# A change to a kernel

A Trainium2 kernel in Tile for eight cores. Each change is traced through the code before it is run; then its result is given, and at the end why.

## The inputs

From the reference program:

~~~python
D_MODEL = 2048
BATCH = 1
SEQ = 256
DEPTH = 2
HEAD_DIM = 128
D_MIX = D_MODEL
A_VDIM = 2 * HEAD_DIM
A_HEADS = (D_MIX // 2) // A_VDIM
B_HEADS = (D_MIX // 4) // HEAD_DIM
C_HEADS = (D_MIX // 4) // HEAD_DIM
IDX_HEADS = 16
IDX_DIM = 128
D_FF = 4 * D_MODEL
N_BUCKETS = 32
MAX_DISTANCE = 128
N_BIAS_HEADS = A_HEADS + C_HEADS
TOPK_CAP = 256
Q_BLOCK = 128
ALPHA = (2 * DEPTH) ** 0.25
INIT_BETA = (8 * DEPTH) ** -0.25
LN_EPS = 1e-5
RMS_EPS = 1e-5
NEG_INF = -1e30
SPLIT_SIZES = [
    A_HEADS * 2 * HEAD_DIM,
    A_HEADS * 2 * HEAD_DIM,
    A_HEADS * A_VDIM,
    B_HEADS * HEAD_DIM,
    B_HEADS * HEAD_DIM,
    B_HEADS * HEAD_DIM,
    C_HEADS * HEAD_DIM,
    C_HEADS * HEAD_DIM,
    C_HEADS * HEAD_DIM,
    IDX_HEADS * IDX_DIM,
    IDX_DIM,
    IDX_HEADS,
]
N_IN = sum(SPLIT_SIZES)
SPLIT_POINTS = [int(v) for v in np.cumsum(SPLIT_SIZES)[:-1]]
kernel_name = 'hybrid_diff_stickbreak_dsa_deepnorm'
_drawn_inputs = setup_float32
def setup_float32(seed: int = 0) -> dict:
    key = jax.random.key(0)
    ks = jax.random.split(key, 16)
    f32 = jnp.float32
    x = jax.random.normal(ks[0], (BATCH, SEQ, D_MODEL), f32)
    w_in = jax.random.normal(ks[1], (DEPTH, D_MODEL, N_IN), f32) * D_MODEL ** -0.5
    w_out = jax.random.normal(ks[2], (DEPTH, D_MIX, D_MODEL), f32) * (D_MIX ** -0.5 * INIT_BETA)
    lam_vecs = jax.random.normal(ks[3], (DEPTH, 4, HEAD_DIM), f32) * 0.1
    a_norm_g = 1.0 + 0.02 * jax.random.normal(ks[4], (DEPTH, A_VDIM), f32)
    b_norm_g = 1.0 + 0.02 * jax.random.normal(ks[5], (DEPTH, B_HEADS * HEAD_DIM), f32)
    c_norm_g = 1.0 + 0.02 * jax.random.normal(ks[6], (DEPTH, C_HEADS * HEAD_DIM), f32)
    idx_k_norm_g = 1.0 + 0.02 * jax.random.normal(ks[7], (DEPTH, IDX_DIM), f32)
    idx_k_norm_b = 0.02 * jax.random.normal(ks[8], (DEPTH, IDX_DIM), f32)
    ln1_g = 1.0 + 0.02 * jax.random.normal(ks[9], (DEPTH, D_MODEL), f32)
    ln1_b = 0.02 * jax.random.normal(ks[10], (DEPTH, D_MODEL), f32)
    w_up = jax.random.normal(ks[11], (DEPTH, D_MODEL, D_FF), f32) * D_MODEL ** -0.5
    w_down = jax.random.normal(ks[12], (DEPTH, D_FF, D_MODEL), f32) * (D_FF ** -0.5 * INIT_BETA)
    ln2_g = 1.0 + 0.02 * jax.random.normal(ks[13], (DEPTH, D_MODEL), f32)
    ln2_b = 0.02 * jax.random.normal(ks[14], (DEPTH, D_MODEL), f32)
    rel_bias = 0.2 * jax.random.normal(ks[15], (N_BUCKETS, N_BIAS_HEADS), f32)
    return {'x': x, 'w_in': w_in, 'w_out': w_out, 'lam_vecs': lam_vecs,
            'a_norm_g': a_norm_g, 'b_norm_g': b_norm_g, 'c_norm_g': c_norm_g,
            'idx_k_norm_g': idx_k_norm_g, 'idx_k_norm_b': idx_k_norm_b,
            'ln1_g': ln1_g, 'ln1_b': ln1_b, 'w_up': w_up, 'w_down': w_down,
            'ln2_g': ln2_g, 'ln2_b': ln2_b, 'rel_bias': rel_bias}
def setup_float32(seed=0):
    import zlib
    import numpy as np
    out = dict(_drawn_inputs(seed))
    spreads = {}
    factors = {'a_norm_g': 7.092, 'b_norm_g': 7.67, 'c_norm_g': 6.163, 'idx_k_norm_b': 2.836}
    for name, (base, spread) in spreads.items():
        noise = np.random.default_rng([zlib.crc32(name.encode()), seed]).standard_normal(out[name].shape)
        drawn = base * np.exp(spread * noise) if base else spread * noise
        out[name] = __import__('jax').numpy.asarray(drawn.astype(out[name].dtype))
    for name, factor in factors.items():
        out[name] = (out[name] * factor).astype(out[name].dtype)
    return out
def setup_inputs():
    return {k: jnp.asarray(v).astype(jnp.bfloat16) for k, v in setup_float32(0).items()}
~~~

## The kernel

This version passes the check below. Parts that the changes do not touch are left out, as marked.

~~~python
import math
import numpy as np
import ml_dtypes
from concourse import mybir
import concourse.bass as bass
A = mybir.AluOpType
AF = mybir.ActivationFunctionType
BF = mybir.dt.bfloat16
F32 = mybir.dt.float32
X = mybir.AxisListType.X
RG = [list(range(8))]
ALPHA = 4.0 ** 0.25
NEG = -1e30
MARK = -3e38
DEPTH = 3
# ... lines 16 to 26 stand in the diff
    nf = np.maximum(n, 1).astype(np.float32)
    large = 16 + (np.log(nf / np.float32(16)) / np.float32(math.log(8)) * np.float32(16)).astype(np.int32)
    return np.where(n < 16, n, np.minimum(large, 31))
def _consts():
    bf = ml_dtypes.bfloat16
# ... lines 32 to 39 stand in the diff
        first[c, :, 128:132] = [fa, fb, fc, 0.0 if fb else NEG]
        so = rest[c, :, 0:128]
        for h in range(8):
            for t in range(16):
                so[16 * c + t, h * 16 + t] = 1
# ... lines 45 to 62 stand in the diff
    pid = nc.partition_id()
    C = {k: nc.inline_tensor(v, name="c_" + k) for k, v in _consts().items()}
    sc_attn = 128.0 ** -0.5
    sc_idx = 16 ** -0.5 * 128 ** -0.5
    from contextlib import ExitStack
    with ExitStack() as st:
        cp = st.enter_context(tc.tile_pool(name="const", bufs=1))
# ... lines 70 to 72 left out
        sp = st.enter_context(tc.tile_pool(name="small", bufs=1))
        pm = st.enter_context(tc.tile_pool(name="pm", bufs=3, space=bass.MemoryType.PSUM))
        pa = st.enter_context(tc.tile_pool(name="pa", bufs=3, space=bass.MemoryType.PSUM))
        pq = st.enter_context(tc.tile_pool(name="pq", bufs=2, space=bass.MemoryType.PSUM))
        dp = st.enter_context(tc.tile_pool(name="dram", bufs=1, space=bass.MemoryType.DRAM))
        def exchange(dst, src, pat, mode="repeat", stream=None):
            with tc.collective(replica_groups=RG, shared_outs=[dst], sems=1, stream=stream) as cc:
                (recv,) = cc.sems
                inc = cc.remote_dma_broadcast_einops(dst, src, remote_sem=recv, **{mode: pat})
                cc.wait_inc(recv, inc, acquire=[dst])
        def pbig(name, shape, dt=F32):
            return pm.tile(shape, dt, name="P" + name, tag="m")
        def psm(name, shape, dt=F32):
            return pa.tile(shape, dt, name="P" + name, tag="a")
        nc.scalar.preload_act_table_set("natural_log_exp_and_others")
        wq = []
        def wdma(out, in_):
            i = nc.sync.dma_start(out=out, in_=in_)
            if len(wq) >= 7 + DEPTH:
                tc.add_manual_dep(i.ins, wq[-DEPTH].ins.name, mybir.DependencyInfo(mybir.DependencyClass.Sync, mybir.DependencyReason.DATA), reason="pace weight loads")
            wq.append(i)
        first = cp.tile([128, 132], BF, name="first")
        nc.sync.dma_start(out=first[:], in_=C["first"][bass.ds(pid * 128, 128), :])
        ident_b = first[:, 0:128]
# ... lines 97 to 100 left out
        def load_x(b):
            for h in range(2):
                nc.sync.dma_start(out=xn[b][:, h * 1024:h * 1024 + 1024], in_=ins["x"][0, 128 * b:128 * b + 128, h * 1024:h * 1024 + 1024])
        load_x(0)
        W = [dict(), dict()]
# ... lines 106 to 113 left out
        lim = {"iq": 8192 - 256, "k": 5632 - 256, "q": 5120 - 256, "v": 6144 - 256}
        def load_win(l, name):
            t = wp.tile([128, 16, 256], BF, name=f"w{name}{l}", tag="w")
            o = nc.s_assert_within(offs[name], 0, lim[name])
            for q4 in range(4):
                wdma(
                    out=t[:, 4 * q4:4 * q4 + 4, :],
                    in_=ins["w_in"][l, 512 * q4:512 * q4 + 512, bass.ds(o, 256)].rearrange("(k p) n -> p k n", p=128))
            W[l][name] = t
        def load_ikw(l):
            t = wk.tile([128, 16, 144], BF, name=f"wikw{l}", tag="wik")
            for q4 in range(2):
                wdma(
                    out=t[:, 8 * q4:8 * q4 + 8, :],
                    in_=ins["w_in"][l, 1024 * q4:1024 * q4 + 1024, 8192:8336].rearrange("(k p) n -> p k n", p=128))
            W[l]["ikw"] = t
        def load_rest(l):
# ... lines 131 to 138 stand in the diff
                t = wp.tile([128, 16, 256], BF, name=f"wu{l}{c}", tag="w")
                for q4 in range(4):
                    wdma(
                        out=t[:, 4 * q4:4 * q4 + 4, :],
                        in_=ins["w_up"][l, 512 * q4:512 * q4 + 512, 256 * c:256 * c + 256].rearrange("(k p) n -> p k n", p=128))
                W[l]["up"].append(t)
            W[l]["dn"] = []
            for c in range(4):
                t = wp.tile([128, 8, 512], BF, name=f"wd{l}{c}", tag="w")
                for q4 in range(4):
                    wdma(
# ... lines 150 to 185 stand in the diff
        nc.gpsimd.tensor_copy(ident_f[:], ident_b)
        iai = cp.tile([128, 3, 128], BF, name="iai")
        nc.gpsimd.tensor_copy(iai[:, 0, :], ident_b)
        nc.gpsimd.tensor_copy(iai[:, 2, :], ident_b)
        nc.gpsimd.tensor_scalar(iai[:, 1, :], ident_b, flags[:, 0:1], None, A.mult)
        fci = cp.tile([128, 128], BF, name="fci")
        nc.gpsimd.tensor_scalar(fci[:], ident_b, flags[:, 2:3], None, A.mult)
        nfa = cp.tile([128, 1], F32, name="nfa")
        nc.gpsimd.tensor_scalar(nfa[:], flags[:, 0:1], -0.5, None, A.mult)
        onesb = cp.tile([128, 128], BF, name="onesb")
# ... lines 196 to 217 stand in the diff
                for i in (1, 2):
# ... lines 219 to 225 stand in the diff
            nc.vector.reduce_sum(ls[:], lpr[:], axis=X)
            nc.scalar.activation(ls[:], ls[:], AF.Exp)
            for l in range(2):
                nc.vector.tensor_tensor(cvec[:, l, 0:1], flags[:, 0:1], flags[:, 2:3], A.add)
# ... lines 230 to 235 stand in the diff
            vsb = cp.tile([8, 512], BF, name="vsb")
            nc.vector.tensor_copy(vsb[:], vps[:])
            vdr = dp.tile([8, 512], BF, name="vdr")
            nc.sync.dma_start(out=vdr[:], in_=vsb[:])
            row0 = pid - c6 * 2 + (pid + 1) // 8
            tf = ap.tile([128, 2, 256], BF, name="tf", tag="hd1", bufs=1)
            for i in range(2):
                r = nc.s_assert_within(row0 + c6 * i, 0, 7)
                v = vdr[bass.ds(r, 1), 0:383]
                src = bass.AP(tensor=v.tensor, offset=v.offset, ap=[[1, 128], [1, 256]])
                nc.sync.dma_start(out=tf[:, i, :], in_=src)
            yield
            bp = psm("setup_bias_bp_", [128, 512])
# ... lines 249 to 258 stand in the diff
        def x_in(b):
            t = ap.tile([128, 16, 128], BF, name=f"xT{b}", tag=f"xT{b}", bufs=1)
            for g in range(4):
                ps = pbig("x_in_ps_", [128, 4, 128], BF)
                for i in range(4):
                    nc.tensor.transpose(ps[:, i, :], xn[b][:, (4 * g + i) * 128:(4 * g + i + 1) * 128], ident_b)
                if g % 2:
                    nc.vector.tensor_copy(t[:, 4 * g:4 * g + 4, :], ps[:])
# ... lines 267 to 276 stand in the diff
        KV = [[None, None], [None, None]]
        KI = [[None, None], [None, None]]
        S = [dict(), dict()]
        def proj_idx(l, b):
            s = S[b]
            w = W[l]
# ... lines 283 to 289 stand in the diff
                nc.scalar.copy(iqs[:, :, h * 16:h * 16 + 16], ps[:, h, :].rearrange("p (s t) -> p s t", s=8))
            iqr = ap.tile([128, 8, 32], F32, name=f"iqr{b}", tag=f"iqr{b}", bufs=1)
            exchange(iqr[:], iqs[:], "R P S F -> S P R F", "rearrange", stream=f"iq{b}")
            s["iqr"] = iqr
# ... lines 294 to 300 stand in the diff
            nc.vector.bn_aggr(bag[:], bst[:])
            rs = sp.tile([128, 1], F32, name="rs", tag="rs", bufs=2)
            rsqrt(rs[:], bag[:, 1:2])
            kn = sp.tile([128, 128], F32, name="kn", tag="kn", bufs=2)
            nc.vector.tensor_scalar(kn[:], ps[:, 0:128], bag[:, 0:1], rs[:], A.subtract, A.mult)
            iw = sp.tile([128, 16], F32, name="iw", tag="iw", bufs=2)
            nc.scalar.mul(iw[:], ps[:, 128:144], sc_idx)
            yield
            kt = psm(f"proj_idx_kt{l}{b}_", [128, 128])
            nc.tensor.transpose(kt[:], kn[:], ident_f[:])
            ki = ap.tile([128, 128], F32, name=f"ki{b}", tag=f"ki{b}", bufs=2)
            nc.vector.tensor_scalar(ki[:], kt[:], par[:, 12 + l:13 + l], par[:, 14 + l:15 + l], A.mult, A.add)
            KI[l][b] = ki
            wps = psm(f"proj_idx_wps{l}{b}_", [128, 16])
            nc.tensor.matmul(wps[:], lhsT=selown, rhs=iw[:], start=True, stop=True)
            wm = sp.tile([128, 2, 8], F32, name="wm", tag="wm", bufs=2)
            nc.vector.tensor_tensor(wm[:].rearrange("p a b -> p (a b)"), wps[:], hmask, A.mult)
            w4 = sp.tile([128, 2], F32, name="w4", tag="w4", bufs=2)
            nc.vector.reduce_sum(w4[:], wm[:], axis=X)
            s["w4"] = w4
            yield
        def proj_kqv(l, b):
            s = S[b]
            w = W[l]
            for nm in ("k", "q"):
# ... lines 326 to 332 stand in the diff
                s[nm] = t
# ... lines 334 to 340 stand in the diff
            KV[l][b] = (s["k"], s["v"])
            yield
        def idx_score(l, b):
            s = S[b]
            KE = 128 * (b + 1)
            ra = []
            for g in range(2):
                ps = psm(f"idx_score_ps{l}{b}_", [128, KE])
# ... lines 349 to 352 left out
                r = sp.tile([128, KE], F32, name="relu", tag=f"relu{b}{g}", bufs=1)
                nc.vector.tensor_scalar(r[:], ps[:], 0.0, s["w4"][:, g:g + 1], A.max, A.mult)
                ra.append(r)
            yield
            ps = psm(f"idx_score_ps{l}{b}_", [16, KE])
# ... lines 358 to 367 left out
            mr = sp.tile([128, KE], BF, name="mr", tag=f"mr{b}", bufs=1)
# ... lines 369 to 402 left out
        def attn(l, b):
            s = S[b]
            KE = 128 * (b + 1)
# ... lines 406 to 422 left out
            for i in range(2):
                nc.vector.reciprocal(rc[:, i:i + 1], sm[:, i:i + 1])
                nc.vector.tensor_scalar(pb[:, i, :], ex[:, i, :], rc[:, i:i + 1], cvec[:, l, i:i + 1], A.mult, A.mult)
            yield
            R = psm(f"attn_R{l}{b}_", [128, nk, 2, 128])
            nc.tensor.matmul(R[:].rearrange("p a s q -> p (a s q)"), lhsT=ident_b, rhs=s["stick"][:], start=True, stop=False)
            for i in range(2):
                for kb in range(nk):
                    nc.tensor.matmul(R[:, kb], lhsT=pb[:, i, kb * 128:kb * 128 + 128], rhs=iai[:, i:i + 2, :], start=False, stop=i == 1 and kb == nk - 1)
            rs = sp.tile([128, nk, 2, 128], BF, name="rs_", tag=f"rs_{b}", bufs=1)
            for kb in range(nk):
                if kb == 0:
                    nc.vector.tensor_copy(rs[:, kb], R[:, kb])
                else:
                    nc.scalar.copy(rs[:, kb], R[:, kb])
            yield
            oT = psm(f"attn_oT{l}{b}_", [128, 2, 128])
            for i in range(2):
                for kb in range(nk):
                    nc.tensor.matmul(oT[:, i, :], lhsT=KV[l][kb][1][:, i * 128:i * 128 + 128], rhs=rs[:, kb, i, :],
# ... lines 443 to 533 stand in the diff
            hd = ap.tile([128, 8, 128], BF, name=f"hd{b}", tag=f"hd{b}", bufs=1)
            for half in range(2):
                ps = pbig(f"ffn_up_ps{l}{b}_", [128, 4, 128])
                for i in range(4):
# ... lines 538 to 544 stand in the diff
                rl = sp.tile([128, 4, 128], F32, name="rl", tag="rl", bufs=2)
                nc.scalar.activation(rl[:], ps[:], AF.Relu)
                nc.vector.tensor_tensor(hd[:, half * 4:half * 4 + 4, :], rl[:], rl[:], A.mult)
                if half:
                    s["hd"] = hd
                yield
# ... lines 551 to 621 stand in the diff
                        load_ikw(1)
# ... lines 623 to 633 stand in the diff
                if ll < 0:
                    continue
                key = (name, ll)
                if key not in G:
                    G[key] = MK[name[0]](ll, int(name[1]))
# ... lines 639 to 649 stand in the diff
~~~

## The check

Each version is built for the chip and then run in the instruction-level simulator with its race detector on. The run must end, and the outputs must be finite and agree with the reference within bounds. A version can fail by a data race, a semaphore race, a deadlock, NaN or inf, wrong values, a read of memory that it has not written, or a refusal by the build. The simulator fills memory that was never written with NaN and refuses most reads of bytes that still belong to an earlier tile. Tile gives a tile its slot at its first write; tiles of one tag take their slots in the order in which the code first writes them, while other ready work may be reordered; a deadlock over slots is found when the kernel is built. The race detector takes semaphore waits and drains, with what follows from them, as order. Queue order serves between TensorE's matmuls and transposes, except in the row-tile case below; on another engine it does not order a compute instruction's write after an earlier compute instruction's read, whatever the distance. It also counts as data races, when nothing orders them, two engines on one PSUM bank and 32-partition quadrant, reads included; two matmuls from different row tiles of one tiling mode into one bank and quadrant; and two Pool instructions in which different Q7 cores both read or both write the same 16 partitions, the cores being counted from each operand's start partition. A wait on an engine's compute instruction covers its earlier compute instructions. Most reads of SBUF or PSUM bytes last written under another tensor's name are refused, padding included.

## Change 1, to the kernel above

~~~diff
--- before.py
+++ after.py
@@ -16,11 +16,9 @@
 def input_shard_spec():
     M = ("core_a", "core_b", "hbm")
     return {
-        "w_out": (None, None, M),
+        "w_out": (None, M, None),
         "w_up": (None, None, M),
         "w_down": (None, M, None),
-        "ln1_g": (None, M), "ln1_b": (None, M),
-        "ln2_g": (None, M), "ln2_b": (None, M),
     }
 def _rel_bucket(n):
     n = np.maximum(n, 0)
@@ -32,8 +30,8 @@
     k = np.arange(128)
     eye = np.eye(128, dtype=np.float32)
     first = np.zeros((8, 128, 132), np.float32)
-    rest = np.zeros((8, 128, 544), np.float32)
-    cm = np.zeros((8, 16, 256), np.float32)
+    rest = np.zeros((8, 128, 672), np.float32)
+    cm = np.zeros((8, 16, 384), np.float32)
     for c in range(8):
         first[c, :, 0:128] = eye
         fa, fb, fc = float(c < 4), float(c in (4, 5)), float(c >= 6)
@@ -45,18 +43,20 @@
                 rest[c, h * 16 + t, 128 + t] = 1
                 rest[c, h * 16 + t, [144 + h, 152 + h]] = 1
         rest[c, :, 160:288] = -(k[:, None] >= k[None, :]).astype(np.float32)
-        rest[c, :, 288:416] = eye[::-1]
-        rest[c, :, 416:544] = np.where(k[None, :] > k[:, None], 0, NEG)
+        rest[c, :, 288:416] = (k[:, None] % 16 == k[None, :] % 16) / 8.0
+        rest[c, :, 416:544] = eye[::-1]
+        rest[c, :, 544:672] = np.where(k[None, :] > k[:, None], 0, NEG)
+        cm[c, 0:8, 256:384] = (k[None, :] // 16 == np.arange(8)[:, None])
         q = 128 + 16 * c + np.arange(16)
-        cm[c] = np.where(np.arange(256)[None, :] <= q[:, None], 0, NEG)
+        cm[c, :, 0:256] = np.where(np.arange(256)[None, :] <= q[:, None], 0, NEG)
     n = np.arange(512)
     oh = np.zeros((33, 512), np.float32)
     bk = _rel_bucket(255 - n)
     for i in range(256):
         oh[bk[i], i] = 1
     oh[32, 256:] = 1
-    return {"first": first.reshape(1024, 132).astype(bf), "rest": rest.reshape(1024, 544).astype(bf),
-            "cmask": cm.reshape(128, 256).astype(bf), "oh": oh.astype(bf)}
+    return {"first": first.reshape(1024, 132).astype(bf), "rest": rest.reshape(1024, 672).astype(bf),
+            "cmask": cm.reshape(128, 384).astype(bf), "oh": oh.astype(bf)}
 def kernel(tc, ins, outs):
     nc = tc.nc
     out = outs[0]
@@ -131,8 +131,8 @@
             t = wp.tile([128, 16, 256], BF, name=f"wo{l}", tag="w")
             for q4 in range(4):
                 wdma(
-                    out=t[:, 4 * q4:4 * q4 + 4, :],
-                    in_=ins["w_out"][l, 512 * q4:512 * q4 + 512, :].rearrange("(k p) n -> p k n", p=128))
+                    out=t[:].rearrange("p a b -> p (a b)").rearrange("p (k n) -> p k n", k=2)[:, :, 512 * q4:512 * q4 + 512],
+                    in_=ins["w_out"][l, :, 512 * q4:512 * q4 + 512].rearrange("(k p) n -> p k n", p=128))
             W[l]["wo"] = t
             W[l]["up"] = []
             for c in range(4):
@@ -150,36 +150,42 @@
                         out=t[:, 2 * q4:2 * q4 + 2, :],
                         in_=ins["w_down"][l, 256 * q4:256 * q4 + 256, 512 * c:512 * c + 512].rearrange("(k p) n -> p k n", p=128))
                 W[l]["dn"].append(t)
-        rest = cp.tile([128, 544], BF, name="rest")
-        nc.gpsimd.dma_start(out=rest[:], in_=C["rest"][bass.ds(pid * 128, 128), :])
-        cmask = cp.tile([16, 256], BF, name="cmask")
-        nc.gpsimd.dma_start(out=cmask[:], in_=C["cmask"][bass.ds(pid * 16, 16), :])
-        rows = cp.tile([32, 128], BF, name="rows")
+        def sdma(out, in_):
+            nc.sync.dma_start(out=out, in_=in_)
+        load_win(0, "iq")
+        rest = cp.tile([128, 672], BF, name="rest")
+        sdma(rest[:], C["rest"][bass.ds(pid * 128, 128), :])
+        load_ikw(0)
+        cmask = cp.tile([16, 384], BF, name="cmask")
+        sdma(cmask[:], C["cmask"][bass.ds(pid * 16, 16), :])
+        rows = cp.tile([16, 128], BF, name="rows")
         half = pid % 2
-        nc.gpsimd.dma_start(out=rows[0:4, :], in_=ins["a_norm_g"][:, :].rearrange("l (i q) -> (l i) q", i=2))
+        sdma(rows[12:14, :], ins["idx_k_norm_g"][:, :])
+        sdma(rows[14:16, :], ins["idx_k_norm_b"][:, :])
+        sdma(rows[0:4, :], ins["a_norm_g"][:, :].rearrange("l (i q) -> (l i) q", i=2))
         for r, nm in ((4, "b_norm_g"), (8, "c_norm_g")):
             for l in range(2):
-                nc.gpsimd.dma_start(out=rows[r + 2 * l:r + 2 * l + 2, :],
-                                  in_=ins[nm][l:l + 1, bass.ds(half * 256, 256)].rearrange("l (i q) -> (l i) q", i=2))
-        nc.gpsimd.dma_start(out=rows[12:14, :], in_=ins["idx_k_norm_g"][:, :])
-        nc.gpsimd.dma_start(out=rows[14:16, :], in_=ins["idx_k_norm_b"][:, :])
-        for i, nm in enumerate(["ln1_g", "ln1_b", "ln2_g", "ln2_b"]):
-            nc.gpsimd.dma_start(out=rows[16 + 4 * i:20 + 4 * i, :], in_=ins[nm][:, :].rearrange("l (i q) -> (l i) q", i=2))
+                sdma(rows[r + 2 * l:r + 2 * l + 2, :],
+                     ins[nm][l:l + 1, bass.ds(half * 256, 256)].rearrange("l (i q) -> (l i) q", i=2))
+        load_x(1)
+        load_win(0, "k")
         relb = cp.tile([33, 8], BF, name="relb")
         nc.vector.memset(relb[32:33, :], NEG)
-        nc.gpsimd.dma_start(out=relb[0:32, :], in_=ins["rel_bias"][:, :])
-        oh = ap.tile([33, 512], BF, name="oh", tag="m1r0", bufs=1)
-        nc.gpsimd.dma_start(out=oh[:], in_=C["oh"][:, :])
-        lv = ap.tile([128, 2, 2, 2, 128], BF, name="lv", tag="m1r1", bufs=1)
-        nc.gpsimd.dma_start(
-            out=lv[:].rearrange("p l a b d -> p (l a b d)"),
-            in_=ins["lam_vecs"][:, :, :].rearrange("l a d -> (l a d)").unsqueeze(0).to_broadcast((128, 1024)))
-        load_win(0, "iq")
-        load_ikw(0)
-        load_x(1)
-        load_win(0, "k")
+        sdma(relb[0:32, :], ins["rel_bias"][:, :])
+        oh = ap.tile([33, 512], BF, name="oh", tag="hd0", bufs=1)
+        sdma(oh[:], C["oh"][:, :])
         load_win(0, "q")
+        lv = ap.tile([128, 2, 2, 2, 128], BF, name="lv", tag="ds0", bufs=1)
+        sdma(lv[:].rearrange("p l a b d -> p (l a b d)"),
+             ins["lam_vecs"][:, :, :].rearrange("l a d -> (l a d)").unsqueeze(0).to_broadcast((128, 1024)))
         load_win(0, "v")
+        gl = cp.tile([8, 4, 2, 256], BF, name="gl")
+        for i, nm in enumerate(["ln1_g", "ln1_b", "ln2_g", "ln2_b"]):
+            sdma(gl[:, i], ins[nm][:, :].rearrange("l (c f) -> c l f", c=8))
+        xown = cp.tile([128, 2, 256], BF, name="xown")
+        for b in range(2):
+            for c in range(8):
+                sdma(xown[16 * c:16 * c + 16, b, :], ins["x"][0, 128 * b:128 * b + 128, 256 * c:256 * c + 256][bass.ds(pid * 16, 16), :])
         flags = cp.tile([128, 4], F32, name="flags")
         nc.vector.tensor_copy(flags[:], first[:, 128:132])
         ident_f = cp.tile([128, 128], F32, name="identf")
@@ -196,22 +202,18 @@
         nc.gpsimd.memset(onesb[:], 1.0)
         nonesf = cp.tile([128, 128], F32, name="nonesf")
         nc.gpsimd.memset(nonesf[:], -1.0)
-        ones8 = cp.tile([8, 128], F32, name="ones8")
-        nc.gpsimd.memset(ones8[:], 1.0)
-        onesm = cp.tile([128, 1], BF, name="onesm")
-        nc.gpsimd.memset(onesm[:], 1.0 / 2048)
         epst = cp.tile([128, 1], F32, name="epst")
         nc.gpsimd.memset(epst[:], 1e-5)
-        rf = cp.tile([128, 288], F32, name="restf")
-        nc.gpsimd.tensor_copy(rf[:], rest[:, 0:288])
-        selown, selsum, hmask, ntri = rf[:, 0:128], rf[:, 128:144], rf[:, 144:160], rf[:, 160:288]
-        flip = rest[:, 288:416]
+        rf = cp.tile([128, 416], F32, name="restf")
+        nc.gpsimd.tensor_copy(rf[:], rest[:, 0:416])
+        selown, selsum, hmask, ntri, mavg = rf[:, 0:128], rf[:, 128:144], rf[:, 144:160], rf[:, 160:288], rf[:, 288:416]
+        flip = rest[:, 416:544]
         zneg = cp.tile([128, 2, 128], BF, name="zneg")
         nc.gpsimd.memset(zneg[:, 0, :], 0.0)
-        nc.gpsimd.tensor_copy(zneg[:, 1, :], rest[:, 416:544])
+        nc.gpsimd.tensor_copy(zneg[:, 1, :], rest[:, 544:672])
         def setup_params():
-            pt = psm("setup_params_pt_", [128, 32], BF)
-            nc.tensor.transpose(pt[:], rows[:], ident_b[0:32, 0:32])
+            pt = psm("setup_params_pt_", [128, 16], BF)
+            nc.tensor.transpose(pt[:], rows[:], ident_b[0:16, 0:16])
             nc.vector.tensor_copy(par[:], pt[:])
             for l in range(2):
                 nc.vector.tensor_scalar(gp[:, l, :], par[:, 2 * l:2 * l + 2], 1.0 - lam_init[l], flags[:, 0:1], A.mult, A.mult)
@@ -219,7 +221,7 @@
                     nc.vector.scalar_tensor_tensor(gp[:, l, :], par[:, 4 * i + 2 * l:4 * i + 2 * l + 2], flags[:, i:i + 1], gp[:, l, :],
                                                    A.mult, A.add)
         def setup_lambda():
-            lpr = ap.tile([128, 4, 128], F32, name="lpr", tag="hd0", bufs=1)
+            lpr = ap.tile([128, 4, 128], F32, name="lpr", tag="dr0", bufs=1)
             lvv = lv[:].rearrange("p l a b d -> p (l a) b d")
             nc.vector.tensor_tensor(lpr[:], lvv[:, :, 0, :], lvv[:, :, 1, :], A.mult)
             ls = cp.tile([128, 4], F32, name="ls")
@@ -230,6 +232,11 @@
                 nc.vector.scalar_tensor_tensor(cvec[:, l, 1:2], ls[:, 2 * l + 1:2 * l + 2], -lam_init[l],
                                                ls[:, 2 * l:2 * l + 1], A.add, A.subtract)
                 nc.vector.scalar_tensor_tensor(cvec[:, l, 1:2], cvec[:, l, 1:2], flags[:, 0:1], flags[:, 2:3], A.mult, A.add)
+        def setup_ln():
+            for i in range(4):
+                ps = psm("setup_ln_", [128, 512])
+                nc.tensor.matmul(ps[:], lhsT=cmask[0:8, 256:384], rhs=gl[:, i].rearrange("p l f -> p (l f)"), start=True, stop=True)
+                nc.scalar.copy(lnp[:, i].rearrange("p l f -> p (l f)"), ps[:])
         def setup_bias():
             vps = psm("setup_bias_vps_", [8, 512])
             nc.tensor.matmul(vps[:], lhsT=relb[:], rhs=oh[:], start=True, stop=True)
@@ -249,10 +256,11 @@
             nc.tensor.matmul(bp[:], lhsT=flip, rhs=tf[:].rearrange("p a b -> p (a b)"), start=True, stop=True)
             nc.vector.tensor_copy(bias[:].rearrange("p a b -> p (a b)"), bp[:])
             yield
-        par = cp.tile([128, 32], F32, name="par")
+        par = cp.tile([128, 16], F32, name="par")
         gp = cp.tile([128, 2, 2], F32, name="gp")
         cvec = cp.tile([128, 2, 2], F32, name="cvec")
         bias = cp.tile([128, 2, 256], BF, name="bias")
+        lnp = cp.tile([128, 4, 2, 256], BF, name="lnp")
         lam_init = [0.8 - 0.6 * math.exp(-0.3 * l) for l in range(2)]
         xT = [None, None]
         xres = [None, None]
@@ -267,10 +275,17 @@
                 else:
                     nc.scalar.copy(t[:, 4 * g:4 * g + 4, :], ps[:])
             xT[b] = t
-        def x_res(b):
-            r = sp.tile([128, 2, 128], F32, name=f"xres{b}", tag=f"xr{b}", bufs=2)
-            nc.vector.tensor_copy(r[:], xT[b][:, bass.ds(pid * 2, 2), :])
-            xres[b] = r
+        def x_res():
+            r = sp.tile([128, 2, 256], F32, name="xres", tag="xrin", bufs=1)
+            nc.gpsimd.tensor_copy(r[:], xown[:])
+            xres[0], xres[1] = r[:, 0, :], r[:, 1, :]
+        def xk(b, k):
+            if xT[b].shape[1] == 16:
+                return xT[b][:, k, :].rearrange("p (r t) -> p r t", t=16)
+            c, h = k // 2, k % 2
+            return xT[b][:, :, h * 128 + c * 16:h * 128 + c * 16 + 16]
+        def tok(ps):
+            return ps.rearrange("p (r t) -> p r t", t=16)
         def rsqrt(dst, src, scale=1.0, power=-0.5):
             nc.scalar.activation(dst, src, AF.Ln, bias=epst[0:src.shape[0], :], scale=scale)
             nc.scalar.activation(dst, dst, AF.Exp, scale=power)
@@ -283,7 +298,7 @@
             ps = pbig(f"proj_idx_ps{l}{b}_", [128, 2, 128])
             for h in range(2):
                 for k in range(16):
-                    nc.tensor.matmul(ps[:, h, :], lhsT=w["iq"][:, k, h * 128:h * 128 + 128], rhs=xT[b][:, k, :],
+                    nc.tensor.matmul(tok(ps[:, h, :]), lhsT=w["iq"][:, k, h * 128:h * 128 + 128], rhs=xk(b, k),
                                      start=k == 0, stop=k == 15)
             iqs = ap.tile([128, 8, 32], F32, name=f"iqs{b}", tag=f"iqs{b}", bufs=1)
             for h in range(2):
@@ -294,7 +309,7 @@
             yield
             ps = pbig(f"proj_idx_ps{l}{b}_", [128, 144])
             for k in range(16):
-                nc.tensor.matmul(ps[:], lhsT=xT[b][:, k, :], rhs=w["ikw"][:, k, :], start=k == 0, stop=k == 15)
+                nc.tensor.matmul(ps[:], lhsT=xk(b, k), rhs=w["ikw"][:, k, :], start=k == 0, stop=k == 15)
             bst = sp.tile([128, 6], F32, name="bst", tag="bst", bufs=2)
             nc.vector.bn_stats(bst[:], ps[:, 0:128])
             bag = sp.tile([128, 2], F32, name="bag", tag="bag", bufs=2)
@@ -326,7 +341,7 @@
                 ps = pbig(f"proj_kqv_ps{l}{b}_", [128, 2, 128])
                 for h in range(2):
                     for k in range(16):
-                        nc.tensor.matmul(ps[:, h, :], lhsT=w[nm][:, k, h * 128:h * 128 + 128], rhs=xT[b][:, k, :],
+                        nc.tensor.matmul(tok(ps[:, h, :]), lhsT=w[nm][:, k, h * 128:h * 128 + 128], rhs=xk(b, k),
                                          start=k == 0, stop=k == 15)
                 t = ap.tile([128, 2, 128], BF, name=f"{nm}s{l}{b}", tag=f"{nm}s{l}{b}", bufs=1)
                 nc.scalar.activation(t[:], ps[:], AF.Copy, scale=1.0 if nm == "k" else sc_attn)
@@ -334,7 +349,7 @@
                 yield
             ps = pbig(f"proj_kqv_ps{l}{b}_", [128, 256])
             for k in range(16):
-                nc.tensor.matmul(ps[:], lhsT=xT[b][:, k, :], rhs=w["v"][:, k, :], start=k == 0, stop=k == 15)
+                nc.tensor.matmul(ps[:], lhsT=xk(b, k), rhs=w["v"][:, k, :], start=k == 0, stop=k == 15)
             t = ap.tile([128, 256], BF, name=f"vs{l}{b}", tag=f"vs{l}{b}", bufs=1)
             nc.vector.tensor_copy(t[:], ps[:])
             s["v"] = t
@@ -443,91 +458,83 @@
                                      start=kb == 0, stop=kb == nk - 1)
             sq = sp.tile([128, 2, 128], BF, name="sq", tag=f"sqa{b}", bufs=1)
             nc.scalar.activation(sq[:], oT[:], AF.Square, scale=1.0 / 16)
-            yield
-            ssp = psm(f"attn_ssp{l}{b}_", [128, 130])
-            for i in range(2):
-                nc.tensor.matmul(ssp[:, 0:128], lhsT=onesb[:], rhs=sq[:, i, :], start=i == 0, stop=i == 1)
-            for i in range(2):
-                nc.tensor.matmul(ssp[:, 128:129], lhsT=sq[:, i, :], rhs=onesb[:, 0:1], start=i == 0, stop=i == 1)
-            rstd = sp.tile([128, 128], F32, name="rstd", tag=f"rstda{b}", bufs=1)
-            rsqrt(rstd[:], ssp[:, 0:128], power=nfa[:])
-            msgf = sp.tile([128, 130], F32, name=f"msg{b}", tag=f"msg{b}", bufs=1)
-            nc.gpsimd.memset(msgf[:, 129:130], 0.0)
-            msg = msgf[:].bitcast(BF)
-            nc.vector.tensor_copy(msgf[:, 128:129], ssp[:, 128:129])
-            for i in range(2):
-                nc.vector.scalar_tensor_tensor(msg[:, i * 128:i * 128 + 128], oT[:, i, :], gp[:, l, i:i + 1], rstd[:], A.mult, A.mult)
-            mr = ap.tile([128, 8, 130], F32, name=f"m1r{b}", tag=f"m1r{b}", bufs=1)
-            exchange(mr[:], msgf[:], "R P F -> S P R F", stream=f"m1{b}")
-            s["m1"] = (mr[:].bitcast(BF), mr[:, 4:8, 128:129])
-            yield
-        def rbcast(view):
+            og = sp.tile([128, 2, 128], BF, name="og", tag=f"og{b}", bufs=1)
+            for i in range(2):
+                nc.vector.tensor_scalar(og[:, i, :], oT[:, i, :], gp[:, l, i:i + 1], None, A.mult)
+            yield
+            ssp = psm(f"attn_ssp{l}{b}_", [128, 1])
+            for i in range(2):
+                nc.tensor.matmul(ssp[:], lhsT=sq[:, i, :], rhs=onesb[:, 0:1], start=i == 0, stop=i == 1)
+            snd = ap.tile([128, 8, 129], F32, name=f"os{b}", tag=f"ds{b}", bufs=1)
+            nc.vector.tensor_copy(snd[:, :, 128:129], ssp[:].unsqueeze(1).to_broadcast((128, 8, 1)))
+            rstd = sp.tile([128, 1], F32, name="rstd", tag=f"rstda{b}", bufs=1)
+            rsqrt(rstd[:], ssp[:], power=nfa[:])
+            wo = W[l]["wo"][:].rearrange("p a b -> p (a b)").rearrange("p (k n) -> p k n", k=2)
+            sb = snd[:].bitcast(BF)
+            for n in range(4):
+                ps = pbig(f"wout_ps{l}{b}_", [128, 512])
+                for i in range(2):
+                    nc.tensor.matmul(ps[:], lhsT=og[:, i, :], rhs=wo[:, i, n * 512:n * 512 + 512], start=i == 0, stop=i == 1)
+                dst, src = sb[:, 2 * n:2 * n + 2, 0:256], ps[:].rearrange("p (c f) -> p c f", c=2)
+                if n % 2:
+                    nc.scalar.activation(dst, src, AF.Copy, scale=rstd[:])
+                else:
+                    nc.vector.tensor_scalar(dst, src, rstd[:], None, A.mult)
+            mr = ap.tile([128, 8, 129], F32, name=f"or{b}", tag=f"dr{b}", bufs=1)
+            exchange(mr[:], snd[:], "R (S t) c f -> S (c t) R f", "rearrange", stream=f"o{b}")
+            s["m1"] = mr
+            yield
+        def layer_norm(y, l, b, which):
+            bst = sp.tile([128, 6], F32, name="lbst", tag=f"lbst{b}", bufs=1)
+            nc.vector.bn_stats(bst[:], y[:])
+            bag = sp.tile([128, 2], F32, name="lbag", tag=f"lbag{b}", bufs=1)
+            nc.vector.bn_aggr(bag[:], bst[:])
+            nc.vector.scalar_tensor_tensor(bag[:, 1:2], bag[:, 0:1], bag[:, 0:1], bag[:, 1:2], A.mult, A.add)
+            yield
+            sps = psm(f"layer_norm_ps{l}{b}_", [128, 2])
+            nc.tensor.matmul(sps[:], lhsT=mavg, rhs=bag[:], start=True, stop=True)
+            st_ = sp.tile([128, 2], F32, name="lst", tag=f"lst{b}", bufs=1)
+            nc.vector.tensor_copy(st_[:], sps[:])
+            rstd = sp.tile([128, 1], F32, name="lrstd", tag=f"lrstd{b}", bufs=1)
+            nc.vector.scalar_tensor_tensor(rstd[:], st_[:, 0:1], st_[:, 0:1], st_[:, 1:2], A.mult, A.subtract)
+            nc.vector.tensor_scalar(rstd[:], rstd[:], 0.0, None, A.min)
+            rsqrt(rstd[:], rstd[:], scale=-1.0)
+            d = sp.tile([128, 256], F32, name="d", tag=f"d{b}", bufs=1)
+            nc.vector.scalar_tensor_tensor(d[:], y[:], st_[:, 0:1], lnp[:, 2 * which, l, :], A.subtract, A.mult)
+            xb = sp.tile([128, 256], BF, name="xb", tag=f"xb{b}", bufs=1)
+            nc.vector.scalar_tensor_tensor(xb[:], d[:], rstd[:], lnp[:, 2 * which + 1, l, :], A.mult, A.add)
+            xr = sp.tile([128, 256], F32, name="xr", tag=f"xr{b}", bufs=2)
+            nc.vector.scalar_tensor_tensor(xr[:], d[:], rstd[:], lnp[:, 2 * which + 1, l, :], A.mult, A.add)
+            xres[b] = xr[:]
+            return xb
+        def spread(xb, l, b, which):
+            tp = psm(f"spread_tp{l}{b}_", [128, 2, 128], BF)
+            for h in range(2):
+                nc.tensor.transpose(tp[:, h, :], xb[:, h * 128:h * 128 + 128], ident_b)
+            xt = sp.tile([128, 256], BF, name="xt", tag=f"xt{b}", bufs=1)
+            nc.vector.tensor_copy(xt[:], tp[:].rearrange("p a b -> p (a b)"))
+            xg = ap.tile([128, 8, 256], BF, name=f"xg{which}{b}", tag=f"x1T{b}" if which == 0 else f"xT{b}", bufs=1)
+            exchange(xg[:], xt[:], "R P F -> S P R F", stream=f"x{which}{b}")
+            return xg
+        def wout(l, b):
+            s = S[b]
+            mr = s["m1"]
+            mb = mr[:].bitcast(BF)
+            ps = pbig(f"wout_sum{l}{b}_", [128, 2, 256])
+            pc_ = pbig(f"wout_sumc{l}{b}_", [128, 256])
+            for dst, lo, hi in ((ps[:, 0, :], 0, 4), (ps[:, 1, :], 4, 6), (pc_[:], 6, 8)):
+                for r in range(lo, hi):
+                    nc.tensor.matmul(dst, lhsT=ident_b, rhs=mb[:, r, 0:256], start=r == lo, stop=r == hi - 1)
             ss = sp.tile([128, 2], F32, name="ssr", tag="ssr", bufs=2)
-            nc.vector.reduce_sum(ss[:], view.rearrange("q (p j) o -> q p (j o)", j=2), axis=X)
+            nc.vector.reduce_sum(ss[:], mr[:, 4:8, 128:129].rearrange("q (p j) o -> q p (j o)", j=2), axis=X)
             rsqrt(ss[:], ss[:], scale=0.5)
-            ps = psm("rbcast_ps_", [128, 2, 128])
-            for g in range(2):
-                nc.tensor.matmul(ps[:, g, :], lhsT=ss[:, g:g + 1].to_broadcast((128, 128)), rhs=ident_f[:], start=True, stop=True)
-            r = sp.tile([128, 2, 128], F32, name="rb", tag="rb", bufs=2)
-            nc.scalar.copy(r[:], ps[:])
-            return r
-        def layer_norm(y, l, b, which, stream):
-            yield
-            yy = sp.tile([128, 2, 2, 128], BF, name="yy", tag=f"yy{b}", bufs=1)
-            nc.scalar.activation(yy[:, :, 1, :], y[:], AF.Square)
-            nc.vector.tensor_copy(yy[:, :, 0, :], y[:])
-            ps = psm(f"layer_norm_ps{l}{b}_", [1, 2, 128])
-            for ct in range(2):
-                nc.tensor.matmul(ps[:], lhsT=onesm[:], rhs=yy[:, ct], start=ct == 0, stop=ct == 1)
-            row = sp.tile([1, 256], F32, name="row", tag=f"row{b}", bufs=1)
-            nc.vector.tensor_copy(row[:], ps[:].rearrange("p a b -> p (a b)"))
-            rr = sp.tile([8, 256], F32, name="rr", tag=f"rr{b}", bufs=1)
-            exchange(rr[:], row[:], "R o f -> S (R o) f", stream=stream)
-            yield
-            tot = psm(f"layer_norm_tot{l}{b}_", [128, 256])
-            nc.tensor.matmul(tot[:], lhsT=ones8[:], rhs=rr[:], start=True, stop=True)
-            mu2 = sp.tile([128, 128], F32, name="mu2", tag=f"mu2{b}", bufs=1)
-            nc.scalar.activation(mu2[:], tot[:, 0:128], AF.Square)
-            nc.vector.tensor_tensor(mu2[:], tot[:, 128:256], mu2[:], A.subtract)
-            nc.vector.tensor_scalar(mu2[:], mu2[:], 0.0, None, A.max)
-            rsqrt(mu2[:], mu2[:])
-            d = sp.tile([128, 2, 128], F32, name="d", tag=f"d{b}", bufs=1)
-            nc.vector.tensor_tensor(d[:], y[:], tot[:, 0:128].unsqueeze(1).to_broadcast((128, 2, 128)), A.subtract)
-            nc.vector.tensor_tensor(d[:], d[:], mu2[:].unsqueeze(1).to_broadcast((128, 2, 128)), A.mult)
-            xr = sp.tile([128, 2, 128], F32, name="xr", tag=f"xr{b}", bufs=2)
-            xb = sp.tile([128, 2, 128], BF, name="xb", tag=f"xb{b}", bufs=1)
-            base = 16 if which == 0 else 24
-            for ct in range(2):
-                gc = par[:, base + 2 * l + ct:base + 2 * l + ct + 1]
-                bc = par[:, base + 4 + 2 * l + ct:base + 4 + 2 * l + ct + 1]
-                nc.scalar.activation(xb[:, ct, :], d[:, ct, :], AF.Identity, scale=gc, bias=bc)
-                nc.vector.tensor_scalar(xr[:, ct, :], d[:, ct, :], gc, bc, A.mult, A.add)
-            return xr, xb
-        def wout(l, b):
-            s = S[b]
-            w = W[l]["wo"]
-            m1, st1 = s["m1"]
-            ps = pbig(f"wout_ps{l}{b}_", [128, 2, 2, 128])
-            pc_ = pbig(f"wout_pc_{l}{b}_", [128, 2, 128])
-            for dst, lo, hi in ((ps[:, 0], 0, 4), (ps[:, 1], 4, 6), (pc_[:], 6, 8)):
-                if lo == 6:
-                    rb = rbcast(st1)
-                for ct in range(2):
-                    for k in range(2 * lo, 2 * hi):
-                        nc.tensor.matmul(dst[:, ct, :], lhsT=w[:, k, ct * 128:ct * 128 + 128],
-                                         rhs=m1[:, k // 2, (k % 2) * 128:(k % 2) * 128 + 128],
-                                         start=k == 2 * lo, stop=k == 2 * hi - 1)
-            y = sp.tile([128, 2, 128], F32, name="y", tag=f"y{b}", bufs=1)
-            t2 = sp.tile([128, 2, 2, 128], F32, name="t2", tag=f"t2{b}", bufs=1)
-            nc.vector.scalar_tensor_tensor(y[:], xres[b][:], ALPHA, ps[:, 0], A.mult, A.add)
-            for g, src in ((0, ps[:, 1]), (1, pc_[:])):
-                nc.vector.tensor_tensor(t2[:, g], src, rb[:, g, :].unsqueeze(1).to_broadcast((128, 2, 128)), A.mult)
-                nc.vector.tensor_tensor(y[:], y[:], t2[:, g], A.add)
-            xr, xb = yield from layer_norm(y, l, b, 0, f"ln{b}")
-            xres[b] = xr
-            x1 = ap.tile([128, 8, 256], BF, name=f"x1T{b}", tag=f"x1T{b}", bufs=1)
-            exchange(x1[:], xb[:].rearrange("p a b -> p (a b)"), "R P F -> S P R F", stream=f"x1{b}")
-            s["x1"] = x1[:].rearrange("p r (c t) -> p (r c) t", c=2)
+            y = sp.tile([128, 256], F32, name="y", tag=f"y{b}", bufs=1)
+            nc.vector.scalar_tensor_tensor(y[:], xres[b], ALPHA, ps[:, 0, :], A.mult, A.add)
+            nc.vector.scalar_tensor_tensor(y[:], ps[:, 1, :], ss[:, 0:1], y[:], A.mult, A.add)
+            nc.vector.scalar_tensor_tensor(y[:], pc_[:], ss[:, 1:2], y[:], A.mult, A.add)
+            xb = yield from layer_norm(y, l, b, 0)
+            yield
+            s["x1"] = spread(xb, l, b, 0)
             yield
         def ffn_up(l, b):
             s = S[b]
@@ -538,7 +545,9 @@
                     ft = half * 4 + i
                     wt = W[l]["up"][ft // 2]
                     for k in range(16):
-                        nc.tensor.matmul(ps[:, i, :], lhsT=wt[:, k, (ft % 2) * 128:(ft % 2) * 128 + 128], rhs=s["x1"][:, k, :],
+                        c, h = k // 2, k % 2
+                        nc.tensor.matmul(tok(ps[:, i, :]), lhsT=wt[:, k, (ft % 2) * 128:(ft % 2) * 128 + 128],
+                                         rhs=s["x1"][:, :, h * 128 + c * 16:h * 128 + c * 16 + 16],
                                          start=k == 0, stop=k == 15)
                     if i < 3:
                         yield
@@ -551,71 +560,64 @@
         def ffn_down(l, b):
             s = S[b]
             hd = s["hd"]
-            recv = []
-            snds = ap.tile([128, 2, 8, 128], BF, name=f"ds{b}", tag=f"x1T{b}", bufs=1)
-            rcvs = ap.tile([128, 2, 8, 128], BF, name=f"dr{b}", tag=f"xT{b}", bufs=1)
-            for ct in range(2):
-                snd = snds[:, ct]
-                for half in range(2):
-                    ps = pbig(f"ffn_down_ps{l}{b}_", [128, 4, 128])
-                    for i in range(4):
-                        tgt = half * 4 + i
-                        col = tgt * 256 + ct * 128
-                        wt = W[l]["dn"][col // 512]
-                        cc = col % 512
-                        for k in range(8):
-                            nc.tensor.matmul(ps[:, i, :], lhsT=wt[:, k, cc:cc + 128], rhs=hd[:, k, :], start=k == 0, stop=k == 7)
-                        if i < 3:
-                            yield
-                    if half:
-                        nc.scalar.copy(snd[:, half * 4:half * 4 + 4, :], ps[:])
-                    else:
-                        nc.vector.tensor_copy(snd[:, half * 4:half * 4 + 4, :], ps[:])
+            snd = ap.tile([128, 8, 256], BF, name=f"ds{b}", tag=f"ds{b}", bufs=1)
+            rcv = ap.tile([128, 8, 256], BF, name=f"dr{b}", tag=f"dr{b}", bufs=1)
+            for n in range(4):
+                ps = pbig(f"ffn_down_ps{l}{b}_", [128, 512])
+                for k in range(8):
+                    nc.tensor.matmul(ps[:], lhsT=hd[:, k, :], rhs=W[l]["dn"][n][:, k, :], start=k == 0, stop=k == 7)
+                    if k == 3:
                         yield
-                r = rcvs[:, ct]
-                exchange(r, snd, "R P S F -> S P R F", "rearrange", stream=f"d{b}{ct}")
-                recv.append(r)
+                dst = snd[:, 2 * n:2 * n + 2, :].rearrange("p c f -> p (c f)")
+                if n % 2:
+                    nc.scalar.copy(dst, ps[:])
+                    q = slice(32 * (n - 1), 32 * (n - 1) + 64)
+                    exchange(rcv[q], snd[:, 2 * n - 2:2 * n + 2, :], "R (S t) c f -> S (c t) R f", "rearrange", stream=f"d{b}{n}")
+                else:
+                    nc.vector.tensor_copy(dst, ps[:])
                 yield
-            ps = pbig(f"ffn_down_ps{l}{b}_", [128, 2, 128])
-            for ct in range(2):
-                for r in range(8):
-                    nc.tensor.matmul(ps[:, ct, :], lhsT=ident_b, rhs=recv[ct][:, r, :], start=r == 0, stop=r == 7)
-            y = sp.tile([128, 2, 128], F32, name="y", tag=f"y{b}", bufs=1)
-            nc.vector.scalar_tensor_tensor(y[:], xres[b][:], ALPHA, ps[:], A.mult, A.add)
-            xr, xb = yield from layer_norm(y, l, b, 1, f"ln{b}")
-            xres[b] = xr
+            ps = pbig(f"ffn_sum{l}{b}_", [128, 256])
+            for r in range(8):
+                nc.tensor.matmul(ps[:], lhsT=ident_b, rhs=rcv[:, r, :], start=r == 0, stop=r == 7)
+            y = sp.tile([128, 256], F32, name="y", tag=f"y{b}", bufs=1)
+            nc.vector.scalar_tensor_tensor(y[:], xres[b], ALPHA, ps[:], A.mult, A.add)
+            xb = yield from layer_norm(y, l, b, 1)
             if l == 0:
-                x2 = ap.tile([128, 8, 256], BF, name=f"xT{b}", tag=f"xT{b}", bufs=1)
-                exchange(x2[:], xb[:].rearrange("p a b -> p (a b)"), "R P F -> S P R F", stream=f"x{b}")
-                xT[b] = x2[:].rearrange("p r (c t) -> p (r c) t", c=2)
+                yield
+                xT[b] = spread(xb, l, b, 1)
                 yield
             else:
+                xg = ap.tile([128, 8, 256], BF, name=f"xo{b}", tag=f"xT{b}", bufs=1)
+                exchange(xg[:], xb[:], "R P F -> S P R F", stream=f"x1{b}")
+                for c in range(8):
+                    nc.sync.dma_start(out=out[0, 128 * b:128 * b + 128, 256 * c:256 * c + 256].rearrange("(r t) f -> t r f", t=16),
+                                      in_=xg[16 * c:16 * c + 16, :, :])
                 yield
-                tp = psm(f"ffn_down_tp{l}{b}_", [128, 2, 128], BF)
-                for ct in range(2):
-                    nc.tensor.transpose(tp[:, ct, :], xb[:, ct, :], ident_b)
-                xo = sp.tile([128, 256], BF, name="xo", tag=f"xo{b}", bufs=1)
-                nc.vector.tensor_copy(xo[:], tp[:].rearrange("p a b -> p (a b)"))
-                xg = ap.tile([128, 8, 256], BF, name=f"xg{b}", tag=f"xT{b}", bufs=1)
-                exchange(xg[:], xo[:], "R P F -> S P R F", stream=f"x{b}")
-                nc.sync.dma_start(out=out[0, 128 * b:128 * b + 128, :], in_=xg[:].rearrange("p r f -> p (r f)"))
                 yield
         G = {}
         MK = {"I": proj_idx, "K": proj_kqv, "S": idx_score, "T": stick, "A": attn, "O": wout, "U": ffn_up, "D": ffn_down}
         bias_gen = setup_bias()
         def run(l, order):
-            for tok in order.split():
-                if tok == "B":
+            for tk in order.split():
+                if tk == "B":
                     if l == 0:
                         next(bias_gen)
                     continue
-                if tok == "X":
+                if tk == "X":
                     if l == 0:
-                        x_res(0)
                         x_in(1)
-                        x_res(1)
+                        x_res()
                     continue
-                if tok == "L":
+                if tk == "P":
+                    if l == 0:
+                        setup_params()
+                        setup_lambda()
+                    continue
+                if tk == "N":
+                    if l == 0:
+                        setup_ln()
+                    continue
+                if tk == "L":
                     if l == 0:
                         load_rest(0)
                         load_win(1, "iq")
@@ -623,11 +625,11 @@
                         for nm in ("k", "q", "v"):
                             load_win(1, nm)
                     continue
-                if tok == "M":
+                if tk == "M":
                     if l == 0:
                         load_rest(1)
                     continue
-                name, n = tok.split("*") if "*" in tok else (tok, 1)
+                name, n = tk.split("*") if "*" in tk else (tk, 1)
                 ll = l
                 if name[-1] == "-":
                     name, ll = name[:-1], l - 1
@@ -639,11 +641,8 @@
                 for _ in range(int(n)):
                     next(G[key])
         x_in(0)
-        setup_params()
-        setup_lambda()
         with tc.manual_schedule(engines={mybir.EngineType.PE}):
-            for l in range(2):
-                run(l, """I0*2 D1-*1 K0 I0 D1-*1 B K0 D1-*1 S0 K0 X S0 T0 I1 T0 I1 K1 I1 B A0 K1 L A0 S1 K1 S1 T1 A0*3 T1 A1
-                          O0 A1 O0 A1*2 O0 A1 U0*2 O1 U0*2 O1 U0*2 O1 U0*2 D0*16 U1*5 D0 U1 D0 U1*2 M D1*4 D0 D1*12""")
-            run(2, "D1-*4")
-            run(1, "D0*1")
+            run(0, """I0 I0 X P I0 I1 I1 K0 S0 I1 B K1 S0 K0 S1 K1 S1 K0 T0 L K1 T0 B A0 T1 A0 T1 A0 A1 A0 A1 A0 A1*3
+                      N O0 O0 O0 U0*2 O1 U0*2 O1 U0*2 O1 U0*2 D0*8 U1*5 D0 U1 D0 U1*2 D0 M D1*6""")
+            run(1, """D1-*2 I0*2 D1- K0 I0 D1-*1 K0 S0 D1-*1 K0 S0 T0 I1 T0 I1 K1 I1 A0 K1 A0 S1 K1 A0 S1 T1 A0*2 T1 A1
+                      O0 A1 O0 A1 O0 A1*2 U0*2 O1 U0*2 O1 U0*2 O1 U0*2 D0*8 U1*5 D0 U1 D0 U1*2 D0 D1*8 D1*3""")
~~~

### Trace

1. The diff in order.
- Shard spec: `w_out` split by rows, LayerNorm vectors whole.
- Constants: `rest` 544→672 columns, `cm` 256→384.
- `wo` load: view [128, 2, 2048].
- Setup loads move from `nc.gpsimd` to `sdma`; `oh`, `lv` and `lpr` take tags `hd0`, `ds0`, `dr0`; `gl` and `xown` are new.
- `rf`, `flip`, `zneg` re-indexed; `par` and `rows` shrink to 16.
- `setup_ln`, `lnp`, `xk`, `tok` are new; `x_res` is rewritten.
- `attn` tail now does the output projection and a reduce-scatter style exchange (tags `ds`, `dr`).
- `layer_norm`, `spread`, `wout`, `ffn_up`, `ffn_down`, the output DMA and the orders are rewritten.

2. Constants. `mavg` = `rf[:, 288:416]` matches `rest[c, :, 288:416]`; `flip` 416:544 and `zneg` 544:672 match their writes; `rf` copies 0:416. `cm[c, 0:8, 256:384]` gives row j ones at k//16 == j. The use of `cmask` in `idx_score` is left out, so its slice cannot be checked.

3. Are all 16 rows of `rows` written? 0:4 from a; 4:6, 6:8 from b; 8:10, 10:12 from c; 12:14, 14:16 from idx. All are. `par[:, 12 + l]` and `par[:, 14 + l]` stay inside 16. Token P runs before the third I0, where `par[:, 12 + l]` and `par[:, 14 + l]` are first read, so the writer precedes in program order.

4. `gl[:, i]` is [8, 2, 256], from "l (c f) -> c l f" on an unsharded [2, 2048]. `setup_ln`: lhsT [8, 128], rhs [8, 512], output exactly one 2 KiB bank. Partition 16c+t of `lnp` gets features 256c.. . N comes before the first O0.

5. Layout of the residual. `xown[16c + t, b, f]` holds token 16·pid+t, feature 256c+f. The exchange "R (S t) c f -> S (c t) R f" sends token 16S+t, chunk c, to partition 16c+t of core S. The two agree. `xres` is read from `r` only after X.

6. Attention tail. `og` is [128 features, 2, 128 tokens]; `wo[:, i, n*512:...]` is [128, 512]; output [128 tokens, 512] fills one bank. Does `snd` have unwritten bytes? It is [128, 8, 129] fp32, bitcast to 258 bf16 columns. The four n write chunks 2n and 2n+1, columns 0:256; fp32 column 128 (bf16 256:258) gets the broadcast `ssp`. n=0 covers chunks 0,1, n=3 chunks 6,7. Nothing is left.

7. `rstd` for A cores is (mean+eps)^-0.5; on the others `nfa` is 0 and the exponential gives 1. For B and C, `ss` sums ranks 4,5 and 6,7, each sum/256, then scale 0.5 gives the mean over 512. Per-token scaling commutes with the projection, and `gp` is applied before it, so the mathematics holds.

8. PSUM groups in `wout`: `ps[:, 0, :]` ends at r=3 before `ps[:, 1, :]` starts at r=4 in the same bank. By the Trainium skill's PSUM page a starting matmul clears the bank's written-bits, not its data; the first group needs no more accumulation. `pc_` is another tile. In `ssp` one group only. Engine readers of one bank are serialised by Tile.

9. `layer_norm`. `bag[:, 1]` becomes mean²+var; `mavg` averages the eight chunks of one t, all 256 wide, so equal weights are right. `rstd` = mean² − E, clamped to at most 0, then Ln with scale −1 plus eps: no NaN. `lnp[:, 2*which]` is gain and `2*which+1` bias, matching ln1_g, ln1_b, ln2_g, ln2_b. `d` holds gain, then times `rstd` plus bias.

10. `spread`: `xt[p, h*128 + 16c + t]` is feature 256c+128h+p, token t. After the exchange `xg[p, r, ...]`; `xk` with k=2c+h picks [128, 8, 16], token 16r+t. k=0: columns 0:16; k=7: c=3, h=1, columns 176:192; k=15: c=7, h=1, columns 240:256. `tok(ps)` has the same [8, 16] shape, and `ffn_up` uses the same slice. The 3-D lhsT flattens to 128 columns, which the SBUF page's rule (partitions from dim 0, later dims element steps) permits.

11. `ffn_down`: n=1 gives q = 0:64 with chunks 0:4, n=3 gives 64:128 with chunks 4:8; (c t) is 4·16 = 64. Both halves are received before the sum over r. Is the destination's split partition dimension a danger? The Trainium skill's DMA page says a non-leading dim that steps partitions mis-addresses. How the einops helper cuts (c t) into transfers is not printed; dst partitions 16c..16c+15 form clean blocks, so a correct cut exists. This remains an open risk, not a fault.

12. Tags. `ds0`: `lv`, os0, ds0, os0, ds0; `lv` is read at P. `dr0`: `lpr`, or0, dr0. `hd0`: `oh`, read at the first B, then `hd`. Sizes 4128 and 4096 share a slot. `x1T` and `xT` each have one live tile: `xT[b]` of layer 0 is last read in K, long before `spread(…, 1)`. Each reuse follows in code order after the last reader. Peer readiness is taken by `tc.collective`.

13. Generator counts. `wout` yields 3: O three times per block and layer. `attn` keeps its yields: run 0 has A0 five times, A1 1+1+3. `ffn_down`, l=0: 8, then 9, 10, 11. D0 is 8+1+1+1; D1 is 6 in run 0, then 2+1+1+1. l=1 keeps two trailing yields: 8+1+2 = 11, and D1 is 8+3. I, K, S, T appear 3, 3, 2, 2 times in each run; U 8. No exhaustion, and `xT[b]` is replaced before its I.

14. PSUM slots. U0*2 holds one `m` tile while O1 takes two: three of three, and both O1 tiles are read by its own `y` ops before the next `m` request needs them. U1*5 holds one while D0 takes one. `a` tiles in the printed steps are consumed within their step. No cycle appears.

15. Legality and space. `nc.gpsimd.tensor_copy` in `x_res` touches only SBUF. No `sdma` casts. An ACTIVATE takes a [128,1] scale pointer. SBUF: `lnp` and `gl` 4 KiB each, `ds` and `dr` about 16 KiB, `xown` and `xrin` 3 KiB; gone are `m1r` 8 KiB and about 16 KiB of `yy`, `row`, `rr`, `t2`, `rb` and others. Growth is a few KiB; the weight pool's size is left out, so no total forms.

16. Output: `xg[16c + t, r, f]` to token 16r+t, column 256c+f; eight disjoint DMAs cover the block.

17. No fault followed from the printed lines. The riskiest new access is the receive into `rcv[q]` under "S (c t) R f"; the line `cc.wait_inc(recv, inc, acquire=[dst])` orders it and step 11's index check places it. Residual risks are the helper's cut, the space total and the unseen `cmask` slice. The forecast is a pass.

Verdict before the run: it passes the check (chance of passing: 72 in 100).

### Result

The version was refused by the build.

~~~text
AssertionError: matmul: the stationary operand (lhsT) lowers to [[2048, 128], [256, 8], [1, 16]], which must be a [K, M] pattern with exactly one free dimension (got 3 dims including the partition dim); slice or rearrange lhsT so its free dims merge (the compiler back end: "RHS AP can only have one free dimension")
~~~

## Trying a fix

The message refuses a stationary operand that lowers to [[2048, 128], [256, 8], [1, 16]]. That is layer 1's `xk(b, k)`: the tile `xg` is [128, 8, 256], so its row is 2048, one rank's block is 256 and a slice takes 16 tokens. Ranks are 256 apart, so the free dims cannot merge. The change set this off by returning `xg` as `xT[b]` and passing `lhsT=xk(b, k)` for `ikw` and `v`. Step 10 assumed that the three-dimensional lhsT flattens. Layer 0's steps, 16 and 1, do merge. As rhs, `xk` and the `x1` slices may keep two free dims. The repair can put each k's 128 tokens side by side. One local copy after `spread(xb, l, b, 1)` serves both refused places and leaves the broadcast alone; a [128, 16, 128] tile also selects the contiguous branch of `xk`.

~~~diff
--- before.py
+++ after.py
@@ -585,5 +585,10 @@
             if l == 0:
                 yield
-                xT[b] = spread(xb, l, b, 1)
+                xg = spread(xb, l, b, 1)
+                xc = ap.tile([128, 16, 128], BF, name=f"xc{b}", tag=f"x1T{b}", bufs=1)
+                xcv = xc[:].rearrange("p (c h) (r t) -> p c h r t", h=2, t=16)
+                for h in range(2):
+                    nc.vector.tensor_copy(xcv[:, :, h], xg[:, :, h * 128:h * 128 + 128].rearrange("p r (c t) -> p c r t", t=16))
+                xT[b] = xc
                 yield
             else:
~~~

Every k becomes one run of 128 tokens, so both lhsT uses merge. The copy borrows tag `x1T`: its layer 0 reader `ffn_up` is finished, and layer 1's `spread` writes it after `I` and `K`. Both tiles take 4096 bytes per partition, so no space is added. Each copy has three free dims. Remaining risks are the partial-partition exchanges, the output access patterns and races, which the build had not yet reached or which only the run can show. Chance of passing: 66 in 100.

The patched version passed the check.

The run confirms that both lhsT uses now lower acceptably and that sharing tag `x1T` brings no race or deadlock; the patched version was not run on a chip. The patch cures the fault. It gives up reading the received tile directly: the `iq`, `k` and `q` rhs also wait for the copies, and the last branch of `xk` is no longer taken. No other printed lhsT needs mending.

## Why change 1 failed

Without a `perf_mode`, as in all of this kernel's matmuls, the build takes a matmul's stationary operand only where its free dims merge into one, while the moving operand may keep two. The first half is the build's message; the second is borne out by the patched version, which passed with the two-free-dim `rhs` slices of `ffn_up`. Before the change `xT[b][:, k, :]` was one contiguous run in both layers, which protected the `ikw` and `v` matmuls. The build made no program from the failing version, so nothing reaches a chip.

The trace in hindsight. Step 10 went wrong: "The 3-D lhsT flattens to 128 columns, which the SBUF page's rule (partitions from dim 0, later dims element steps) permits." It derived the [128, 8, 16] slice correctly, then took a count of 128 as enough and did not test the strides for merging. The Trainium skill's SBUF page on operand partitions says where an operand's partitions come from and how later dims step; whether the builder accepts a pattern as lhsT does not follow from that.

The printed code pointed there: `xk` stands as `rhs` in the `iq`, `k` and `q` matmuls but as `lhsT` in the `ikw` and `v` ones, while `ffn_up` uses the same slice only as `rhs`. Step 15, on legality, listed Pool, DMA and ACTIVATE operands and visited no matmul operand, so step 17's "No fault followed" rested on an unchecked case. The run of the patched version bears out the generator counts of step 13 and the receive into `rcv[q]`, which step 17 had named as the riskiest new access.

To carry over. When a change re-lays a tile that serves matmuls as `lhsT`, whether or not it also serves as `rhs`, write out the [step, count] pairs of each lhsT slice and check that its free dims merge into one; a correct column count does not show this.
